# A change to a kernel

A Trainium2 kernel in raw Bass. Each change is traced through the code before it is run; then its result is given, and at the end why.

## The inputs

From the reference program:

~~~python
D_MODEL = 1024
BATCH = 1
SEQ = 512
DEPTH = 1
MLSTM_HEADS = 4
MLSTM_HEAD_DIM = D_MODEL // MLSTM_HEADS
MLSTM_WIDTH = MLSTM_HEADS * MLSTM_HEAD_DIM
MLSTM_CONV = 4
MLSTM_CHUNK = 128
ATTN_GROUPS = ((128, 1), (512, 4), (2048, 16))
ATTN_HEADS_PER_GROUP = 8
ATTN_HEAD_DIM = 64
ATTN_N_GROUPS = len(ATTN_GROUPS)
ATTN_HEADS = ATTN_N_GROUPS * ATTN_HEADS_PER_GROUP
ATTN_WIDTH = ATTN_HEADS * ATTN_HEAD_DIM
ATTN_OUT = ATTN_HEADS_PER_GROUP * ATTN_HEAD_DIM
ATTN_BLOCK = 128
N_BUCKETS = 32
MAX_DISTANCE = 2048
D_FF = -(-8 * D_MODEL // (3 * 256)) * 256
EPS = 1e-6
IN_SIZES = (MLSTM_WIDTH, MLSTM_WIDTH, MLSTM_WIDTH, 2 * MLSTM_HEADS, MLSTM_WIDTH,
            ATTN_WIDTH, ATTN_WIDTH, ATTN_WIDTH, 2 * D_MODEL)
IN_WIDTH = sum(IN_SIZES)
GLA_HEADS = 4
GLA_DK = 128
GLA_DV = 256
GLA_GATE_RANK = 16
GLA_TAU = 16.0
GLA_CHUNK = 64
NSA_HEADS = 8
NSA_GROUPS = 2
NSA_REP = NSA_HEADS // NSA_GROUPS
NSA_DH = 64
NSA_CMP_LEN = 32
NSA_CMP_STRIDE = 16
NSA_SLC_LEN = 64
def setup_inputs(seed=0):
    out = dict(first_inputs(seed))
    for name, value in second_inputs(seed + 1).items():
        if name != "x":
            out[name + "_2"] = value
    return out
def setup_inputs(seed=0):
    import zlib
    import numpy as np
    out = dict(_drawn_inputs(seed))
    spreads = {}
    factors = {'conv_b': 5.586, 'mlstm_norm_g': 4.632, 'nsa_cmp_pe_k_2': 29.98, 'norm_ffn_g': 3.435}
    for name, (base, spread) in spreads.items():
        noise = np.random.default_rng([zlib.crc32(name.encode()), seed]).standard_normal(out[name].shape)
        drawn = base * np.exp(spread * noise) if base else spread * noise
        out[name] = jnp.asarray(drawn.astype(out[name].dtype))
    for name, factor in factors.items():
        out[name] = (out[name] * factor).astype(out[name].dtype)
    return out
~~~

## The kernel

This version passes the check below. Parts that the changes do not touch are left out, as marked.

~~~python
import itertools
import numpy as np
import concourse.bass as bass
from concourse import mybir
from contextlib import ExitStack
D = 1024
S = 512
DFF = 2816
NR = 3
NW = 3
FFN_PARTS = [(0, 8), (8, 16), (16, 22)]
LAST_K = 16
LAST_S = 384
# ... lines 14 to 36 left out
NCON = _at
# ... lines 38 to 45 left out
    def add(name, j, k0=0, k=8):
# ... lines 47 to 120 left out
UNITS = unit_order()
# ... lines 122 to 127 left out
OB = 5
# ... lines 129 to 131 left out
def unit_of(name, j=0, k0=0):
    return AT[(name, j, k0)]
# ... lines 134 to 141 left out
    slot, before, holder, h = {}, {}, [None] * (2 * NW), 0
    for i in range(len(UNITS)):
        p = pair_start(i)
        if UNITS[i][0] in ("if", "small2"):
# ... lines 146 to 157 left out
        for key, at, reader in chunks:
# ... lines 159 to 166 left out
    order, user, slot, before = list(range(NR)), {}, {}, {}
# ... lines 168 to 184 left out
    def next(self, *name):
        self.n += self.by
        self.named(*name)
        return self.sem, self.by
    def named(self, *name):
        assert self.reached.setdefault(name, (self.sem, self.n)) == (self.sem, self.n), name
# ... lines 191 to 193 left out
    def wait_ge(self, sem, value):
        if sem is not None and self.passed.get(id(sem), 0) < value:
            self.passed[id(sem)] = value
            self.eng.wait_ge(sem, value)
# ... lines 198 to 200 left out
class Order:
    def __init__(self):
        self.ring, self.taken, self.turn = [0, 1, 2, 3], 0, 0
        self.holder, self.bank, self.before, self.later = {}, {}, {}, []
        self.turns_apart, self.gates_held, self.fresh, self.steps = False, True, None, []
    def hold(self, bank, *key):
        self.bank[key], self.before[key] = bank, self.holder.get(bank)
        self.holder[bank] = key
    def sum_bank(self, *key):
        self.hold(self.ring[self.taken % len(self.ring)], *key)
        self.taken += 1
    def turn_bank(self, *key):
        self.hold(6 + self.turn % 2, *key)
        self.turn += 1
    def none(self, *a):
        pass
    hi_products = lo_products = none
    activate = start = load = split = products = evict = after = fold = spread = mean = norm_root = none
    conv_in = conv_on = ones = gates_1 = gates_log = gates_scan = gates_2 = bias_vector = store_vectors = gate_columns = none
    load_max = add_diagonal = scores = weights = numerators = normed = gated = split_ya = none
    enter_attention = load_bias = attention_scores = attention_softmax = attention_turn = attention_out = none
    choose_strips = unfold = shares = split_yb = enter_ffn = two_means = two_roots = enter_gla = log_sigmoids = log_sigmoids_log = log_sigmoids_end = none
    decay = decay_exp = final_norm = gla_scores = gla_updates = gla_states = gla_outs = gla_scaled = gla_gated = none
    split_yg = compress_load = compress_blocks = compress = compress_out = none
# ... lines 225 to 230 stand in the diff
    chunk_add = chunk_hi = chunk_lo = forms_x = forms = forms_hi = forms_lo = none
    enter_last = last_products = last_evict = last_fold = last_factor = last_norm = last_add = last_out = none
    x_tokens = o_tokens = tok_products = tok_square = tok_gain = tok_root = tok_final = tok_out = none
class Fill:
    def __init__(self, e, work, points):
        self.e, self.work, self.points = e, list(work), points
        self.total, self.q, self.acc, self.done = 4 * sum(isinstance(x, int) for x in self.work), 0, 0, 0
# ... lines 238 to 317 left out
def ahead(e, i):
    if i + 2 < len(UNITS):
        e.split(i + 2)
    settle(e)
    decays_on(e)
    if i + 5 < len(UNITS):
        e.load(i + 5)
def quarter(e, i, q):
    if q == 0:
        ahead(e, i)
        e.sum_bank("sum", i)
    e.products(i, range(2 * q, 2 * q + 2))
    if q % 2:
        flush(e, not e.turns_apart)
# ... lines 332 to 335 left out
    if UNITS[i][0] in PARTS or UNITS[i][:1] + UNITS[i][2:3] == ("down", 16):
        e.later.append(("unit", i, 1))
def unit(e, i):
# ... lines 339 to 361 left out
def lead(e, a, norm, last=True):
# ... lines 363 to 380 left out
    ahead(e, b)
    quarter(e, c, 0)
    quarter(e, c, 1)
    e.norm_root(norm)
    evict(e, a)
    flush_all(e)
    evict(e, b)
    quarter(e, c, 2)
    quarter(e, c, 3)
    if last:
# ... lines 391 to 417 stand in the diff
    flush_all(e)
    evict(e, b)
    quarter(e, d, 3)
    evict(e, c)
    evict(e, d)
def lead_two(e, a):
    b, c, d = a + 1, a + 2, a + 3
    ahead(e, a)
    for i in (a, b, c):
        e.sum_bank("sum", i)
    e.hold(4, "small")
# ... lines 429 to 440 left out
    for norm in ("n3", "n4"):
# ... lines 442 to 535 left out
    e.ring = [0, 1]
    at = 9
# ... lines 538 to 580 left out
    at, e.turns_apart = unit_of("qa", 1), True
# ... lines 582 to 633 left out
    e.ring = [0, 1, 2, 3]
# ... lines 635 to 640 left out
    e.ring = [0, 1]
# ... lines 642 to 645 left out
    e.ring = [0, 1, 2, 3]
# ... lines 647 to 654 left out
    at = unit_of("gate" + sfx)
# ... lines 656 to 785 left out
    at = unit_of("small2")
# ... lines 787 to 807 left out
    e.ring = [0, 1]
# ... lines 809 to 856 left out
def nsa(e):
    e.enter_nsa()
    at = unit_of("mg")
# ... lines 860 to 919 left out
    out(items[-1])
    e.split_yn(3)
    e.rest_yn(3)
    fill.drain(True)
    e.ring = [0, 1, 2, 3]
    for j in range(8):
# ... lines 926 to 951 stand in the diff
    attention(e)
# ... lines 953 to 959 stand in the diff
    e.finish()
def build(nc, xT_d, wst_d, con_d, col_d, relb_d, oh_d, wa2_d, w1_d, w2_d, out_d, scr_d, mx_d):
    f32 = mybir.dt.float32
    r32 = mybir.dt.float32r
    i32 = mybir.dt.int32
    ALU = mybir.AluOpType
    ACT = mybir.ActivationFunctionType
    AX = mybir.AxisListType.X
    with ExitStack() as ctx:
        def sb(name, shape, dt=f32):
            return ctx.enter_context(nc.sbuf_tensor(name, shape, dt))
        XT = sb("XT", [128, 8, 512])
        H_at = -(-nc.sbuf_base // 32) * 32
        HH = sb("HH", [128, 8, 512], r32)
        HL = sb("HL", [128, 8, 512], r32)
        AH = sb("AH", [128, 8, 512], r32)
        AL = sb("AL", [128, 8, 512], r32)
        RAW = sb("RAW", [128, NR, 1024])
        WH = sb("WH", [128, NW, 1024], r32)
        WL = sb("WL", [128, NW, 1024], r32)
# ... lines 980 to 983 left out
        PS = ctx.enter_context(nc.psum_tensor("PS", [128, 8, 512], f32))
# ... lines 985 to 987 left out
        RC = sb("RC", [128, 16])
# ... lines 989 to 994 left out
        def at(*name):
            return reached[name] if counted else reached.get(name, (None, 0))
        counted = False
        unit_sum = signal("unit_sum")
# ... lines 999 to 1002 left out
        bank_read = signal("bank_read")
        pe_done = {n: signal("pe_" + n) for n in ("norm", "mlstm", "attn", "gla", "nsa")}
        act_done = {n: signal("act_" + n) for n in ("norm", "mlstm", "attn", "ffn", "gla", "nsa")}
        dve_done = {n: signal("dve_" + n) for n in ("norm", "mlstm", "attn", "ffn", "gla", "nsa")}
        pool_done = {n: signal("pool_" + n) for n in ("norm", "mlstm", "ffn", "gla")}
# ... lines 1008 to 1016 left out
        V = A = T = G = S = Mute()
        def f(ap):
            return ap.bitcast(f32)
        def col(name, j=0, p0=0, p1=128, n=1):
            return COL[p0:p1, COLS[name] + j:COLS[name] + j + n]
        def con(name, a=0, b=None, p0=0, p1=128):
            n = {"ident": 128, "big": 128, "mean": 1, "ba": 512, "bc": 124, "m01": 124, "glam": 128,
                 "unfold": 128, "strip": 4, "residue": 4}[name]
            return C[p0:p1, CON[name] + a:CON[name] + (n if b is None else b)]
        def ident(n=128):
            return con("ident", 0, n, 0, n)
# ... lines 1028 to 1048 left out
        def spread_column(x, n=128):
            return bass.AP(x.tensor, x.offset, [list(x.ap[0]), [0, n]])
# ... lines 1051 to 1096 left out
        NM3 = MGN[:, 0:4096].rearrange("p (j t) -> p j t", j=8)
        SN3 = MGN[:, 4096:8192].rearrange("p (j t) -> p j t", j=8)
# ... lines 1099 to 1108 left out
        def weight(X, i, k):
            o = W_SLOT[i, None] * 512 + k * 128
            return X[:, o // 1024, o % 1024:o % 1024 + 128]
# ... lines 1112 to 1138 left out
        TMP = {"post2": parts(nsa_at + 8192, 512, 512, 512, 512)}
        SRC = {"post2": NM3}
        ON_DVE = {"post2": (0, 1)}
# ... lines 1142 to 1178 left out
            return 0 if b else 128
        def last_square(j):
            return SUMS["last"][1 + j % 3 if j else 0]
        def sums(name, n):
            if name == "n1":
                return SUMS[name][n]
            if name == "n5":
# ... lines 1186 to 1191 stand in the diff
            name, j, k0, nk = UNITS[i]
            if name == "vm":
                return (vm1 if j % 2 else yf_m), heads_of(hv[j // 2 % 2])[:, :, j % 2 * 128:j % 2 * 128 + 128]
            if name == "va":
                g, hp = j // 4, j % 4
                o = (3 * g + 2) * 512
# ... lines 1198 to 1203 left out
        class Sync(Order):
# ... lines 1205 to 1218 left out
            def load(s, i):
                name, j, k0, nk = UNITS[i]
                if name == "small2":
                    sp.wait_ge(*at("prod", unit_of("up", 20), 6))
                    S.dma_start(WS, wst_d[i, :, 0:624]).then_inc(*small_in.next("small"))
                    return
                for key in R_BEFORE[i]:
                    sp.wait_ge(*at(*key))
                d = S.dma_start(raw(i)[:, 0:nk * 128], wst_d[i, :, 0:nk * 128])
                d.then_inc(*raw_in[R_SLOT[i]].next("raw", i))
# ... lines 1229 to 1244 left out
            def load_bias(s, hp):
                if hp > 1:
                    sp.wait_ge(*at("free", "qk", hp - 2, 3, 0))
                for i in (0, 1):
                    for g, a, n in ((2, 0, 128), (1, 128, 128), (0, 256, 256)):
                        src = bass.AP(scr_d.tensor, scr_d.offset + (g * 32 + 2 * hp + i) * 384, [[1, 128], [1, n]])
                        d = S.dma_start(BI[hp % 2][:, 512 * i + a:512 * i + a + n], src)
                        d.then_inc(*bias_in[hp % 2].next("bias", hp, i, g))
# ... lines 1253 to 1264 left out
            def enter_last(s):
                sp.wait_ge(*at("unit", unit_of("down2", 7, 0)))
                for d in (0, 1):
                    S.dma_start(GB[d], wst_d[len(UNITS), :, 512 * d:512 * d + 512]).then_inc(*gain_in.next("gain", d))
            def last_out(s, p):
# ... lines 1270 to 1272 left out
                S.dma_start(o, XT[:, 2 * p:2 * p + 2, 0:LAST_S]).then_inc(*out_done[0].next("out", p))
# ... lines 1274 to 1280 left out
        class Tensor(Order):
# ... lines 1282 to 1285 left out
            def keep_warm(s, n):
                pe.wait_ge(*at("free", *s.holder[4]))
                for _ in range(n):
                    T.matmul(PS[:, 4, 0:256], ident(), con("ba", 0, 256), start=True, stop=True)
            def free(s, *key):
                if s.before[key]:
                    pe.wait_ge(*at("free", *s.before[key]))
            def products(s, i, ks):
                name, j, k0, nk = UNITS[i]
                XH, XL, x = moving(name, k0)
                out = PS[:, s.bank["sum", i], :]
                for k in ks:
                    wh, wl = weight(WH, i, k), weight(WL, i, k)
                    if k == 0:
                        s.free("sum", i)
                        pe.wait_ge(*at("lo", i))
                    pe.wait_ge(*at(x, "lo", k))
                    T.matmul(out, wh, XH[:, k, :], start=k == 0, stop=False)
                    T.matmul(out, wh, XL[:, k, :], start=False, stop=False)
                    m = T.matmul(out, wl, XH[:, k, :], start=False, stop=k == nk - 1)
                    if k == nk - 1:
                        m.then_inc(*unit_sum.next("unit", i))
            def gates_products(s, r):
# ... lines 1309 to 1314 left out
                if r:
                    t.then_inc(*pe_done["mlstm"].next("gates", "sum"))
            def small_products(s, r):
# ... lines 1318 to 1325 left out
                if r == 3:
                    t.then_inc(*pe_done["gla"].next("small", "sum"))
            def small_select(s, i):
# ... lines 1329 to 1331 left out
                t.then_inc(*unit_sum.next("unit", i))
            def gates_select(s):
# ... lines 1334 to 1336 left out
                t.then_inc(*unit_sum.next("unit", 2))
            def hi_products(s, i, k):
                name, j, k0, nk = UNITS[i]
                XH, XL, x = moving(name, k0)
                out = PS[:, s.bank["sum", i], :]
                if k == 0:
                    s.free("sum", i)
                    pe.wait_ge(*at("lo", i))
# ... lines 1345 to 1350 stand in the diff
                pe.wait_ge(*at(x, "lo", k))
                T.matmul(PS[:, s.bank["sum", i], :], weight(WH, i, k), XL[:, k, :], start=False, stop=False)
            def pair_products(s, sfx, i, c):
                key, o = {0: (("sum_z", i), 0), 1: (("sum", i), 0), 2: (("sum", i + 1), 256), 3: (("sum", i + 1), 0),
                          4: (("sum_z", i), 256), 5: (("sum", i), 256), 6: (("sum_w", i), 0)}[c]
                out = PS[:, s.bank[key], o:o + 256]
                if c in (0, 1, 2, 6):
# ... lines 1358 to 1360 left out
                pe.wait_ge(*at("lo", i, c))
                wh, wl = chunk(WH, i, c), chunk(WL, i, c)
                for m in range(4):
                    pe.wait_ge(*at("forms", "lo", sfx, m, 0))
                    pe.wait_ge(*at("forms", "lo", sfx, m, 1))
# ... lines 1366 to 1370 left out
                t.then_inc(*unit_sum.next("prod", i, c))
            def fold(s, norm):
                b = s.bank["fold", norm]
                s.free("fold", norm)
                pe.wait_ge(*at("con"))
                for n in two_sums(norm):
                    pe.wait_ge(*(at("sq", norm, 7, 0) if n else at("acc", norm, 6 if len(two_sums(norm)) > 1 else 7)))
                    src = sums(norm, n)
                    for q in range(4):
                        if n == 7 and q == 2:
                            pe.wait_ge(*at("sq", norm, 7))
                        t = T.matmul(PS[:, b, q:q + 1], src[:, q * 128:(q + 1) * 128], con("mean", 0, 1),
                                     start=n + q == 0, stop=n == two_sums(norm)[-1] and q == 3)
                t.then_inc(*pe_done["norm"].next("folded", norm))
            def mean(s, norm):
                b, ns = s.bank["mean", norm], two_sums(norm)
                s.free("mean", norm)
                pe.wait_ge(*at("con"))
                for n in ns:
                    pe.wait_ge(*(at("sq", norm, 7) if n else at("acc", norm, 6 if len(ns) > 1 else 7)))
                    t = T.matmul(PS[:, b, :], spread_column(con("mean", 0, 1)), sums(norm, n), start=n == 0,
                                 stop=n == ns[-1])
                t.then_inc(*pe_done["norm"].next("mean", norm))
            def spread(s, norm, what="spread", c=0, root=None):
                b = s.bank[what, norm]
                s.free(what, norm)
                pe.wait_ge(*at("con"))
                pe.wait_ge(*at(*(root or ("root", norm))))
                for q in range(4):
                    t = T.transpose(PS[:, b, q * 128:(q + 1) * 128], spread_column(RC[:, c + q:c + q + 1]), ident())
                t.then_inc(*pe_done["norm"].next(what, norm))
            def post_factor(s, name):
                s.spread(name, "factor")
            def last_products(s, j, ks):
                out = PS[:, s.bank["last", j], 0:LAST_S]
                s.free("last", j)
                for k in ks:
                    pe.wait_ge(*at("lo", unit_of("last2", 3 * (j // 4) + k // 2, LAST_K)))
                    pe.wait_ge(*at("f216", "lo", k))
# ... lines 1410 to 1413 left out
                m.then_inc(*unit_sum.next("last", j))
# ... lines 1415 to 1427 left out
            def tok_products(s, d, ks):
                out = PS[:, s.bank["tok", d], :]
                for k in ks:
# ... lines 1431 to 1435 left out
                    if k == 5:
                        m.then_inc(*unit_sum.next("tok", d))
# ... lines 1438 to 1708 left out
        class Scalar(Order):
# ... lines 1710 to 1739 left out
            def split(s, i):
                n = UNITS[i][3] * 128
                if UNITS[i][0] == "small2":
                    return
                act.wait_ge(*at("raw", i))
                for key in W_BEFORE[i, None]:
                    act.wait_ge(*at(*key))
                t = A.activation(whole(WH, i, n), raw(i)[:, 0:n], ACT.Copy, scale=1.0)
                t.then_inc(*weight_hi.next("hi", i))
# ... lines 1749 to 1776 left out
            def mean(s, norm):
# ... lines 1778 to 1879 left out
            def scores(s, h, blocks):
# ... lines 1881 to 1886 left out
                for t_ in range(4):
                    n, o, bias = 512 - 128 * t_, wo[t_], acol[:, 4 * t_ + h:4 * t_ + h + 1]
# ... lines 1889 to 1965 left out
            def split_yg(s, h):
                for j in (0, 1):
                    act.wait_ge(*at("free", "on", h, j))
                    t = A.activation(HH[:, 2 * h + j, :], yf[j], ACT.Copy, scale=1.0)
                    t.then_inc(*act_done["gla"].next("yg", "hi", 2 * h + j))
# ... lines 1971 to 1983 left out
            def few_scores(s, it):
# ... lines 1985 to 1988 left out
                A.activation(QNH[i % 2], NQ[i], ACT.Copy, scale=1.0).then_inc(*act_done["nsa"].next("q_hi", i))
# ... lines 1990 to 2007 left out
            def split_yn(s, j):
                act.wait_ge(*at("free", "npv", j))
                act.wait_ge(*at("unit", unit_of("pg", 7)))
                t = A.activation(HH[:, j, :], NQ[j], ACT.Copy, scale=1.0)
                t.then_inc(*act_done["nsa"].next("yn", "hi", j))
            def post_factor(s, name):
                act.wait_ge(*at("folded", name))
                t = A.activation(RC[:, 4:8], PS[:, s.bank["fold", name], 0:4], ACT.Sqrt, bias=col("eps"))
                t.then_inc(*act_done["norm"].next("free", "fold", name))
            def enter_last(s):
                A.activation(RC[:, 15:16], RC[:, 12:13], ACT.Sqrt)
            def last_fold(s):
                act.wait_ge(*at("folded", "last"))
                t = A.activation(RC[:, 4:7], PS[:, s.bank["last_fold",], 0:3], ACT.Sqrt, bias=col("eps"))
                t.then_inc(*act_done["norm"].next("free", "last_fold"))
            def tok_root(s):
                act.wait_ge(*at("tok_bias"))
# ... lines 2025 to 2030 stand in the diff
                    s.scaled_hi("h4", HH, j, XT[:, j, :], col("fpre2", j))
                    t = A.activation(SN3[:, j, :], XT[:, j, :], ACT.Square, scale=1.0)
                    t.then_inc(*act_done["norm"].next("sq", "n5", j))
            def last_evict(s, j):
                act.wait_ge(*at("free", "last", j))
                if j > 3:
                    act.wait_ge(*at("acc", "last", j - 3))
                t = A.activation(last_square(j), OT2[:, j, 0:LAST_S], ACT.Square)
                t.then_inc(*act_done["norm"].next("sq", "last", j))
            def x_tokens(s, d):
                act.wait_ge(*at("x_tok", d))
                t = A.activation(XTK[d], PS[:, s.bank["x_tok", d], :], ACT.Copy, scale=1.0)
                t.then_inc(*act_done["norm"].next("free", "x_tok", d))
            def tok_square(s, d):
                act.wait_ge(*at("tok", d))
                t = A.activation(SQT[d], PS[:, s.bank["tok", d], :], ACT.Square, accum_out=TS[:, d:d + 1])
                t.then_inc(*act_done["norm"].next("sq", "tok", d))
# ... lines 2048 to 2051 left out
        class Vector(Order):
            def start(s):
                V.memset(RC[:, 12:13], 0.0).then_inc(*dve_done["norm"].next("awake"))
                V.memset(VT[:, :], 0.0).then_inc(*dve_done["norm"].next("warm_tile"))
                dve.wait_ge(*at("col"))
                V.tensor_tensor(GG, COL[:, COLS["final_g"]:COLS["final_g"] + 8], GG, ALU.mult).then_inc(
                    *dve_done["norm"].next("gg"))
                for j in range(8):
# ... lines 2060 to 2063 left out
                    elif j % 2:
                        for n in (j - 2, j - 1) if j < 7 else (5, 6, 7):
                            dve.wait_ge(*at("sq", "n1", n))
                            if n > 1:
                                dve.wait_ge(*at("acc", "n1", n - 1))
                            t = V.tensor_tensor(sums("n1", 0), sums("n1", 0), sums("n1", n), ALU.add)
                            t.then_inc(*dve_done["norm"].next("acc", "n1", n))
                V.memset(xc[:, 0:4], 0.0).then_inc(*dve_done["mlstm"].next("conv_start"))
            def scaled_lo(s, x, XH, XL, j, src, g):
                dve.wait_ge(*at(x, "hi", j))
                t = V.scalar_tensor_tensor(out=XL[:, j, :], in0=src, scalar=g, in1=f(XH[:, j, :]), op0=ALU.mult,
                                           op1=ALU.subtract)
                t.then_inc(*dve_done["norm"].next(x, "lo", j))
            def rest_of(s, x, XH, XL, j, src):
                dve.wait_ge(*at(x, "hi", j))
                t = V.tensor_tensor(XL[:, j, :], src, f(XH[:, j, :]), ALU.subtract)
                t.then_inc(*dve_done["norm"].next(x, "lo", j))
            def split(s, i):
                n = UNITS[i][3] * 128
                if lo_on_pool(i):
                    return
                if UNITS[i][0] == "small2":
                    dve.wait_ge(*at("small"))
                    w = WS[:, 0:512].rearrange("p (k c) -> p k c", k=8)
                    t = V.tensor_tensor(w, w, wide(GG, 64), ALU.mult)
                    t.then_inc(*dve_done["gla"].next("small", "scaled"))
                    return
                dve.wait_ge(*at("raw", i))
                dve.wait_ge(*at("hi", i))
                t = V.tensor_tensor(whole(WL, i, n), raw(i)[:, 0:n], f(whole(WH, i, n)), ALU.subtract)
                t.then_inc(*weight_lo.next("lo", i))
            def chunk_add(s, i, c):
# ... lines 2096 to 2101 left out
                elif c == 4:
                    dve.wait_ge(*at("added", i, 2))
                    dve.wait_ge(*at("lo", i, 0))
                    t = V.tensor_tensor(r1[:, 0:512], r1[:, 0:512], r2[:, 0:512], ALU.subtract)
                elif c == 5:
                    dve.wait_ge(*at("added", i, 4))
                    dve.wait_ge(*at("lo", i, 1))
                    t = V.tensor_tensor(r1[:, 512:1024], r1[:, 512:1024], r1[:, 0:512], ALU.add)
                else:
                    dve.wait_ge(*at("added", i, 4))
                    dve.wait_ge(*at("lo", i, 3))
                    t = V.tensor_tensor(r2[:, 512:1024], r2[:, 512:1024], r1[:, 0:512], ALU.add)
                t.then_inc(*dve_done["ffn"].next("added", i, c))
            def chunk_lo(s, i, c):
# ... lines 2116 to 2119 left out
                dve.wait_ge(*at("hi", i, c))
# ... lines 2121 to 2163 left out
                    t = V.tensor_tensor(KEPT[:, 256:512], PS[:, s.bank["sum", i + 1], 256:512], HELD, ALU.add)
# ... lines 2165 to 2182 left out
            def fold(s, norm):
                dve.wait_ge(*at("free", "fold", norm))
                V.reciprocal(RC[:, 0:4], RC[:, 4:8]).then_inc(*dve_done["norm"].next("root", norm))
            def two_means(s):
                dve.wait_ge(*at("mean", "n3"))
                t = V.tensor_scalar(R1, PS[:, s.bank["mean", "n3"], :], EPS, None, ALU.add, ALU.bypass)
# ... lines 2189 to 2193 left out
                t = V.scalar_tensor_tensor(out=RB, in0=R1, scalar=EPS, in1=PS[:, s.bank["mean", "n4"], :], op0=ALU.mult,
                                           op1=ALU.add)
                t.then_inc(*dve_done["norm"].next("both_means"))
                dve_done["norm"].named("free", "mean", "n4")
            def behind_root(s, norm):
                dve.wait_ge(*at("root", norm))
            def post_sum(s, ns):
                for n in ns:
                    dve.wait_ge(*at("sq", "n5", n))
                    if n > 1:
                        dve.wait_ge(*at("acc", "n5", n - 1))
                    V.tensor_tensor(SN3[:, 0, :], SN3[:, 0, :], SN3[:, n, :], ALU.add).then_inc(
                        *dve_done["norm"].next("acc", "n5", n))
# ... lines 2207 to 2644 left out
            def enter_nsa(s):
                dve.wait_ge(*at("yg", "lo", 7))
# ... lines 2647 to 2662 left out
            def nsa_scale(s, it):
# ... lines 2664 to 2667 left out
                V.reciprocal(l, l).then_inc(*dve_done["nsa"].next("inverse", it))
# ... lines 2669 to 2675 left out
            def few_softmax(s, it):
# ... lines 2677 to 2686 left out
                V.tensor_tensor(S3, S3, wide(few_max, 31), ALU.subtract).then_inc(
# ... lines 2688 to 2690 left out
                V.tensor_tensor(QNL[i], NQ[i], f(QNH[i % 2]), ALU.subtract).then_inc(
                    *dve_done["nsa"].next("q_lo", i))
            def few_scale(s, it):
# ... lines 2694 to 2698 left out
                V.reciprocal(few_sum, few_sum).then_inc(*dve_done["nsa"].next("inverse", it))
# ... lines 2700 to 2708 left out
                V.tensor_tensor(S3, S3, wide(few_sum, 31), ALU.mult).then_inc(
                    *dve_done["nsa"].next("p_scaled", it))
            def nsa_turn(s, it, hd):
                n = len(it[2]) * (it[1] + 1) * 128
                if hd == 1:
                    dve.wait_ge(*at("p_turned", it, hd))
                    t = V.tensor_copy(NPT[:, 512:512 + n], PS[:, s.bank["nturn", it, hd], 0:n])
# ... lines 2716 to 2721 stand in the diff
                    dve.wait_ge(*at("x", name, j - 4))
                t = V.scalar_tensor_tensor(out=TMP[name][j % 4], in0=SRC[name][:, j, :], scalar=col(name, j),
                                           in1=PS[:, s.bank["factor", name], :], op0=ALU.mult, op1=ALU.mult)
                t.then_inc(*dve_done["norm"].next("post", name, j))
                if j == 7:
                    dve_done["norm"].named("free", "factor", name)
            def post_next(s, name, j):
                if name == "post2":
                    dve.wait_ge(*at("x", name, j))
                    s.scaled_lo("h4", HH, HL, j, XT[:, j, :], col("fpre2", j))
            def last_evict(s, j):
# ... lines 2733 to 2736 left out
                t.then_inc(*bank_read.next("free", "last", j))
            def last_fold(s):
                dve.wait_ge(*at("sq", "last", 7))
                dve.wait_ge(*at("acc", "last", 6))
                acc = last_square(0)
                t = V.tensor_tensor(acc, acc, last_square(7), ALU.add)
                t.then_inc(*dve_done["norm"].next("acc", "last", 7))
                dve.wait_ge(*at("free", "last_fold"))
                V.reciprocal(RC[:, 0:3], RC[:, 4:7]).then_inc(*dve_done["norm"].next("root", "last"))
            def last_norm(s, j):
# ... lines 2747 to 2750 left out
                t.then_inc(*dve_done["norm"].next("post", "last", j))
            def last_add(s, j):
                if j > 5:
                    x = XT[:, j, 0:LAST_S]
                    dve.wait_ge(*at("post", "last", j))
                    t = V.tensor_tensor(x, x, LT[j], ALU.add)
                    t.then_inc(*dve_done["norm"].next("x", "last", j))
            def tok_gain(s, d):
                dve.wait_ge(*at("sq", "tok", d))
# ... lines 2760 to 2765 left out
            def tok_root(s):
                dve.wait_ge(*at("tok_sqrt"))
                V.reciprocal(TS[:, 4:5], TS[:, 3:4]).then_inc(*dve_done["norm"].next("root", "tok"))
            def tok_final(s, d):
                dve.wait_ge(*at("root", "tok"))
# ... lines 2771 to 2775 left out
            def post_add(s, name, j):
                if j in ON_DVE[name]:
                    dve.wait_ge(*at("post", name, j))
                    V.tensor_tensor(XT[:, j, :], XT[:, j, :], TMP[name][j % 4], ALU.add).then_inc(
                        *dve_done["norm"].next("x", name, j))
        class Pool(Order):
            def start(s):
                G.memset(r3, 1.0).then_inc(*pool_done["mlstm"].next("gate_one"))
                pool.wait_ge(*at("col"))
# ... lines 2785 to 2787 left out
                t.then_inc(*pool_done["mlstm"].next("gates", "scaled"))
            def add_up(s, norm, n):
                if n in two_sums(norm):
                    return
                acc = sums(norm, 0)
                pool.wait_ge(*at("sq", norm, n))
                if n > 1:
                    pool.wait_ge(*at("acc", norm, n - 1))
                t = G.tensor_tensor(acc, acc, sums(norm, n), ALU.add)
                t.then_inc(*pool_done["norm"].next("acc", norm, n))
            def split(s, i):
                n = UNITS[i][3] * 128
                if not lo_on_pool(i):
                    return
                pool.wait_ge(*at("raw", i))
                pool.wait_ge(*at("hi", i))
                t = G.tensor_tensor(whole(WL, i, n), raw(i)[:, 0:n], f(whole(WH, i, n)), ALU.subtract)
                t.then_inc(*weight_lo_pool.next("lo", i))
            def chunk_lo(s, i, c):
# ... lines 2807 to 2810 left out
                pool.wait_ge(*at("hi", i, c))
                t = G.tensor_tensor(chunk(WL, i, c), raw_chunk(i, c), f(chunk(WH, i, c)), ALU.subtract)
                t.then_inc(*weight_lo_pool.next("lo", i, c))
            def forms_lo(s, sfx, m):
                a = 1792 * m
                pool.wait_ge(*at("forms", "hi", sfx, m))
                t = G.tensor_tensor(TL[sfx][:, a + 1024:a + 1792], TF[:, 1024:1792],
                                    f(TH[sfx][:, a + 1024:a + 1792]), ALU.subtract)
                t.then_inc(*pool_done["ffn"].next("forms", "lo", sfx, m, 1))
# ... lines 2820 to 2824 left out
            def evict(s, i):
# ... lines 2826 to 2828 left out
                elif name in ("gate", "gate2"):
# ... lines 2830 to 2832 left out
                    t.then_inc(*pool_done["ffn"].next("silu2", i))
                elif name == "gk":
# ... lines 2835 to 2837 left out
                    G.tensor_tensor(kd, kx, EKD[j % 2], ALU.mult).then_inc(*pool_done["gla"].next("kd", j))
            def rms(s, dst, src, scale, done, *name):
                G.tensor_scalar(dst, src, scale, EPS, ALU.mult, ALU.add).then_inc(*done.next(*name, "mean"))
                pool.wait_ge(*at(*name, "mean"))
                G.tensor_tensor(dst, dst, col("nhalf", 0, n=dst.shape[1]), ALU.pow).then_inc(*done.next(*name))
# ... lines 2843 to 2848 left out
            def last_evict(s, j):
                if 0 < j < 7:
                    pool.wait_ge(*at("sq", "last", j))
                    if j > 1:
                        pool.wait_ge(*at("acc", "last", j - 1))
                    acc = last_square(0)
                    G.tensor_tensor(acc, acc, last_square(j), ALU.add).then_inc(*pool_done["norm"].next("acc", "last", j))
            def last_add(s, j):
                if j < 6:
                    x = XT[:, j, 0:LAST_S]
                    pool.wait_ge(*at("post", "last", j))
                    t = G.tensor_tensor(x, x, LT[j], ALU.add)
                    t.then_inc(*pool_done["norm"].next("x", "last", j))
            def post_add(s, name, j):
                if j not in ON_DVE[name]:
# ... lines 2864 to 2869 stand in the diff
        for x in signals:
            x.n = 0
        counted = True
        V, A, T, G, S = nc.vector, nc.scalar, nc.tensor, nc.gpsimd, nc.sync
        sp, act, pool, dve, pe = Waits(S), Waits(A), Waits(G), Waits(V), Waits(T)
        block = ctx.enter_context(nc.Block())
        @block.sync
# ... lines 2877 to 2890 left out
def constant_tables():
    con = np.zeros((128, NCON), np.float32)
# ... lines 2893 to 3006 left out
def kernel(**inputs):
# ... lines 3008 to 3010 left out
    con, oh = constant_tables()
# ... lines 3012 to 3039 left out
    first = y[:, 0:n].reshape(128, 8, LAST_S).transpose(2, 1, 0).reshape(LAST_S, D)
    return np.ascontiguousarray(np.concatenate([first, y[:, n:4096]]))[None]
~~~

## The check

Each version is built for the chip and then run in the instruction-level simulator with its race detector on. The run must end, and the outputs must be finite and agree with the reference within bounds. A version can fail by a data race, a semaphore race, a deadlock, NaN or inf, wrong values, a read of memory that it has not written, or a refusal by the build. The simulator fills memory that was never written with NaN and refuses most reads of bytes that still belong to an earlier tile. The race detector takes semaphore waits and drains, with what follows from them, as order. Queue order serves between TensorE's matmuls and transposes, except in the row-tile case below; on another engine it does not order a compute instruction's write after an earlier compute instruction's read, whatever the distance. It also counts as data races, when nothing orders them, two engines on one PSUM bank and 32-partition quadrant, reads included; two matmuls from different row tiles of one tiling mode into one bank and quadrant; and two Pool instructions in which different Q7 cores both read or both write the same 16 partitions, the cores being counted from each operand's start partition. A wait on an engine's compute instruction covers its earlier compute instructions. Most reads of SBUF or PSUM bytes last written under another tensor's name are refused, padding included.

## Change 1, to the kernel above

~~~diff
--- before.py
+++ after.py
@@ -225,6 +225,8 @@
     enter_nsa = nsa_scores = nsa_softmax = nsa_scale = nsa_turn = nsa_out = none
     nsa_exp = few_exp = attention_exp = rest_yb = none
     few_scores = few_softmax = few_scale = few_turn = few_out = keep_yn = split_yn = rest_yn = none
+    half_products = half_evict = half_fold = half_factor = half_norm = half_add = half_next = none
+    half_hi = half_lo = weights_hi = weights_lo = none
     post_factor = post_norm = post_next = post_add = post_sum = behind_root = finish = none
     small_products = small_evict = small_select = keep_warm = gates_products = gates_evict = gates_select = none
     pair_products = pair_keep = pair_held = pair_add = pair_silu = pair_hi = pair_lo = none
@@ -391,27 +393,14 @@
         evict(e, c)
 def lead_post(e, a):
     b, c, d = a + 1, a + 2, a + 3
-    for i in (a, b, c):
-        e.sum_bank("sum", i)
-    for k in range(4):
-        for i in (a, b, c):
-            e.hi_products(i, k)
-        for i in (a, b, c):
-            e.lo_products(i, k)
-    for k in (4, 5):
-        for i in (a, b, c):
-            e.products(i, (k,))
-    e.products(a, (6, 7))
-    e.post_sum((1, 2, 3))
+    e.post_sum((1, 2))
     ahead(e, b)
-    e.post_sum((4, 5, 6, 7))
-    e.products(b, (6, 7))
-    e.products(c, (6, 7))
+    e.post_sum((3, 4, 5, 6, 7))
     ahead(e, c)
     quarter(e, d, 0)
-    quarter(e, d, 1)
     e.turn_bank("mean", "n5")
     e.mean("n5")
+    quarter(e, d, 1)
     quarter(e, d, 2)
     e.norm_root("n5")
     evict(e, a)
@@ -926,26 +915,73 @@
         unit(e, unit_of("pn", j))
     flush_all(e)
     first_two(e, unit_of("out2", 0))
-    for j in range(2, 8):
+    for j in range(2, 6):
         unit(e, unit_of("out2", j))
 def post(e, name):
-    e.turn_bank("fold", name)
-    e.fold(name)
-    e.behind_root(name)
-    ahead(e, unit_of("gate2"))
-    e.keep_warm(1)
-    e.turn_bank("factor", name)
-    e.post_factor(name)
-    e.keep_warm(5)
-    for j in range(8):
-        e.post_norm(name, j)
-        if j > 2:
-            e.post_next(name, j - 2)
-        e.post_add(name, j)
-        if j == 1:
-            e.post_next(name, 0)
-    e.post_next(name, 6)
-    e.post_next(name, 7)
+    u, v, g = unit_of("out2", 6), unit_of("out2", 7), unit_of("gate2")
+    ahead(e, u)
+    e.sum_bank("sum", u)
+    e.half_products(u, 0, range(8))
+    e.half_evict(u, 0)
+    e.sum_bank("sum", v)
+    e.half_products(v, 0, range(8))
+    e.half_evict(v, 0)
+    e.load(v + 5)
+    e.ring = [0, 1, 2, 3, 4, OB]
+    e.taken = 6
+    e.hold(6, "fold", name, 0)
+    e.hold(7, "factor", name, 0)
+    e.half_products(u, 1, range(3))
+    e.half_fold(name, 0)
+    e.half_products(u, 1, range(3, 6))
+    e.half_factor(name, 0)
+    e.half_products(u, 1, range(6, 8))
+    e.half_products(v, 1, range(8))
+    e.hold(6, "fold", name, 1)
+    e.hold(6, "factor", name, 1)
+    for j in range(10):
+        if j < 8:
+            e.half_norm(name, j, 0)
+            e.half_add(name, j, 0)
+        if j > 1:
+            e.half_next(name, j - 2, 0)
+        if j == 3:
+            e.half_evict(u, 1)
+            e.weights_hi(g + 1)
+        if j == 4:
+            e.weights_lo(g + 1)
+        if j == 6:
+            e.half_evict(v, 1)
+            e.weights_hi(g + 2)
+    lead_halves(e, g, name)
+    e.load(g + 5)
+    e.weights_lo(g + 2)
+    for j in range(10):
+        if j < 8:
+            e.half_norm(name, j, 1)
+            e.half_add(name, j, 1)
+        if j > 1:
+            e.half_next(name, j - 2, 1)
+def lead_halves(e, a, name):
+    b, c = a + 1, a + 2
+    for i in (a, b, c):
+        e.sum_bank("sum", i)
+    for k in range(8):
+        for i in (a, b):
+            e.half_hi(i, k, 0)
+        for i in (a, b):
+            e.half_lo(i, k, 0)
+        if k == 0:
+            e.half_fold(name, 1)
+        if k == 2:
+            e.half_factor(name, 1)
+    for k in range(8):
+        e.half_hi(c, k, 0)
+        e.half_lo(c, k, 0)
+    for i in (a, b, c):
+        for k in range(8):
+            e.half_hi(i, k, 1)
+            e.half_lo(i, k, 1)
 def program(e):
     e.start()
     mlstm(e)
@@ -953,7 +989,6 @@
     ffn(e, "", "n2")
     gla(e)
     nsa(e)
-    e.ring = [0, 1, 2, 3, 4, OB]
     post(e, "post2")
     ffn(e, "2", "n5")
     last(e)
@@ -1186,6 +1221,8 @@
                 return SN3[:, 0, :]
             a, b, acc = SUMS[name]
             return acc if n == 0 else (a, b)[n % 2]
+        def half(h):
+            return slice(256 * h, 256 * h + 256)
         def two_sums(norm):
             return (0, 7) if norm == "post2" else (0,)
         def unit_tokens(i):
@@ -1345,6 +1382,49 @@
                 pe.wait_ge(*at(x, "hi", k))
                 T.matmul(out, weight(WH, i, k), XH[:, k, :], start=k == 0, stop=False)
                 T.matmul(out, weight(WL, i, k), XH[:, k, :], start=False, stop=False)
+            def half_products(s, i, h, ks):
+                out = PS[:, s.bank["sum", i], half(h)]
+                for k in ks:
+                    if k == 0 and h == 0:
+                        s.free("sum", i)
+                        pe.wait_ge(*at("lo", i))
+                    pe.wait_ge(*at("mt2", "lo", k))
+                    T.matmul(out, weight(WH, i, k), AH[:, k, half(h)], start=k == 0, stop=False)
+                    T.matmul(out, weight(WH, i, k), AL[:, k, half(h)], start=False, stop=False)
+                    m = T.matmul(out, weight(WL, i, k), AH[:, k, half(h)], start=False, stop=k == 7)
+                    if k == 7:
+                        m.then_inc(*(unit_sum.next("unit", i) if h else unit_sum.next("half", i)))
+            def half_fold(s, name, h):
+                b = s.bank["fold", name, h]
+                s.free("fold", name, h)
+                pe.wait_ge(*at("con"))
+                for n in (0, 7):
+                    pe.wait_ge(*(at("sq", name, 7, h) if n else at("acc", name, 6, h)))
+                    for q in (2 * h, 2 * h + 1):
+                        t = T.matmul(PS[:, b, q:q + 1], sums(name, n)[:, q * 128:(q + 1) * 128], con("mean", 0, 1),
+                                     start=n + q == 2 * h, stop=n == 7 and q == 2 * h + 1)
+                t.then_inc(*pe_done["norm"].next("folded", name, h))
+            def half_factor(s, name, h):
+                b = s.bank["factor", name, h]
+                s.free("factor", name, h)
+                pe.wait_ge(*at("root", name, h))
+                for q in (2 * h, 2 * h + 1):
+                    t = T.transpose(PS[:, b, q * 128:(q + 1) * 128], spread_column(RC[:, q:q + 1]), ident())
+                t.then_inc(*pe_done["norm"].next("factor", name, h))
+            def half_hi(s, i, k, h):
+                out = PS[:, s.bank["sum", i], half(h)]
+                if k == 0 and h == 0:
+                    s.free("sum", i)
+                    pe.wait_ge(*at("lo", i))
+                pe.wait_ge(*(at("h4", "hi", k) if h else at("h4", "first hi", k)))
+                T.matmul(out, weight(WH, i, k), HH[:, k, half(h)], start=k == 0, stop=False)
+                T.matmul(out, weight(WL, i, k), HH[:, k, half(h)], start=False, stop=False)
+            def half_lo(s, i, k, h):
+                pe.wait_ge(*(at("h4", "lo", k) if h else at("h4", "first lo", k)))
+                m = T.matmul(PS[:, s.bank["sum", i], half(h)], weight(WH, i, k), HL[:, k, half(h)], start=False,
+                             stop=k == 7)
+                if k == 7:
+                    m.then_inc(*(unit_sum.next("unit", i) if h else unit_sum.next("half", i)))
             def lo_products(s, i, k):
                 name, j, k0, nk = UNITS[i]
                 XH, XL, x = moving(name, k0)
@@ -2025,6 +2105,28 @@
                 act.wait_ge(*at("sq", "tok", 1))
                 t = A.activation(TS[:, 3:4], TS[:, 1:2], ACT.Sqrt, bias=TS[:, 2:3], scale=1.0 / D)
                 t.then_inc(*act_done["norm"].next("tok_sqrt"))
+            def half_evict(s, i, h):
+                j = UNITS[i][1]
+                act.wait_ge(*(at("unit", i) if h else at("half", i)))
+                act.wait_ge(*at("acc", "post2", j - 2))
+                t = A.activation(sums("post2", j)[:, half(h)], PS[:, s.bank["sum", i], half(h)], ACT.Square)
+                t.then_inc(*act_done["norm"].next("sq", "post2", j, h))
+                if j == 6 and h == 0:
+                    A.activation(RC[:, 15:16], RC[:, 12:13], ACT.Sqrt)
+            def half_fold(s, name, h):
+                act.wait_ge(*at("folded", name, h))
+                q = slice(2 * h, 2 * h + 2)
+                t = A.activation(RC[:, 4 + 2 * h:6 + 2 * h], PS[:, s.bank["fold", name, h], q], ACT.Sqrt, bias=col("eps"))
+                t.then_inc(*act_done["norm"].next("free", "fold", name, h))
+            def weights_hi(s, i):
+                s.split(i)
+            def half_next(s, name, j, h):
+                act.wait_ge(*at("x", name, j, h))
+                t = A.activation(HH[:, j, half(h)], XT[:, j, half(h)], ACT.Copy, scale=col("fpre2", j))
+                t.then_inc(*act_done["norm"].next("h4", "hi" if h else "first hi", j))
+                if h:
+                    t = A.activation(SN3[:, j, :], XT[:, j, :], ACT.Square, scale=1.0)
+                    t.then_inc(*act_done["norm"].next("sq", "n5", j))
             def post_next(s, name, j):
                 if name == "post2":
                     act.wait_ge(*at("x", name, j))
@@ -2716,6 +2818,38 @@
                     t.then_inc(*dve_done["nsa"].next("free", "nturn", it, hd))
             def rest_yn(s, j):
                 s.rest_of("yn", HH, HL, j, NQ[j])
+            def half_evict(s, i, h):
+                j = UNITS[i][1]
+                dve.wait_ge(*at("sq", "post2", j, h))
+                t = V.tensor_copy(NM3[:, j, half(h)], PS[:, s.bank["sum", i], half(h)])
+                t.then_inc(*(bank_read.next("free", "sum", i) if h else bank_read.next("copied", i)))
+            def half_fold(s, name, h):
+                dve.wait_ge(*at("free", "fold", name, h))
+                t = V.reciprocal(RC[:, 2 * h:2 * h + 2], RC[:, 4 + 2 * h:6 + 2 * h])
+                t.then_inc(*dve_done["norm"].next("root", name, h))
+            def weights_lo(s, i):
+                s.split(i)
+            def half_norm(s, name, j, h):
+                dve.wait_ge(*at("factor", name, h))
+                if j > 3:
+                    dve.wait_ge(*at("x", name, j - 4, h))
+                t = V.scalar_tensor_tensor(out=TMP[name][j % 4][:, half(h)], in0=NM3[:, j, half(h)], scalar=col(name, j),
+                                           in1=PS[:, s.bank["factor", name, h], half(h)], op0=ALU.mult, op1=ALU.mult)
+                t.then_inc(*dve_done["norm"].next("post", name, j, h))
+                if j == 7:
+                    dve_done["norm"].named("free", "factor", name, h)
+            def half_add(s, name, j, h):
+                if j in ON_DVE[name]:
+                    dve.wait_ge(*at("post", name, j, h))
+                    x = XT[:, j, half(h)]
+                    t = V.tensor_tensor(x, x, TMP[name][j % 4][:, half(h)], ALU.add)
+                    t.then_inc(*dve_done["norm"].next("x", name, j, h))
+            def half_next(s, name, j, h):
+                dve.wait_ge(*at("x", name, j, h))
+                dve.wait_ge(*(at("h4", "hi", j) if h else at("h4", "first hi", j)))
+                t = V.scalar_tensor_tensor(out=HL[:, j, half(h)], in0=XT[:, j, half(h)], scalar=col("fpre2", j),
+                                           in1=f(HH[:, j, half(h)]), op0=ALU.mult, op1=ALU.subtract)
+                t.then_inc(*dve_done["norm"].next("h4", "lo" if h else "first lo", j))
             def post_norm(s, name, j):
                 dve.wait_ge(*at("factor", name))
                 if j > 3:
@@ -2864,6 +2998,21 @@
                     pool.wait_ge(*at("post", name, j))
                     G.tensor_tensor(XT[:, j, :], XT[:, j, :], TMP[name][j % 4], ALU.add).then_inc(
                         *pool_done["norm"].next("x", name, j))
+            def half_evict(s, i, h):
+                if UNITS[i][1] == 6:
+                    acc = sums("post2", 0)[:, half(h)]
+                    pool.wait_ge(*at("sq", "post2", 6, h))
+                    pool.wait_ge(*at("acc", "post2", 5))
+                    t = G.tensor_tensor(acc, acc, sums("post2", 6)[:, half(h)], ALU.add)
+                    t.then_inc(*pool_done["norm"].next("acc", "post2", 6, h))
+            def weights_lo(s, i):
+                s.split(i)
+            def half_add(s, name, j, h):
+                if j not in ON_DVE[name]:
+                    pool.wait_ge(*at("post", name, j, h))
+                    x = XT[:, j, half(h)]
+                    t = G.tensor_tensor(x, x, TMP[name][j % 4][:, half(h)], ALU.add)
+                    t.then_inc(*pool_done["norm"].next("x", name, j, h))
         sp = pe = act = dve = pool = Waits(Mute())
         for engine in (Sync, Tensor, Scalar, Vector, Pool):
             program(engine())
~~~

### Trace

1. The diff, hunk by hunk.
 - Order: no-op names are added for the `half_*` and `weights_*` steps.
 - `lead_post`: the products of a, b, c go; `post_sum` is regrouped; `mean("n5")` moves before `quarter(e, d, 1)`.
 - `nsa`, `post`, `lead_halves`: out2 units 6 and 7 (u, v) are computed in token halves 0:256 and 256:512. Banks 6 and 7 carry fold and factor. The ring of six is set inside `post`, with `taken = 6`.
 - `program`: the ring line goes.
 - `half(h)`: a 256-column slice.
 - Tensor: `half_products`, `half_fold`, `half_factor`, `half_hi`, `half_lo`, on PSUM banks, AH/AL, HH/HL, RC.
 - Scalar: `half_evict` (Square from PSUM), `half_fold`, `weights_hi`, `half_next`.
 - Vector: `half_evict` (copy PSUM to NM3), `half_fold`, `weights_lo`, norm, add, next.
 - Pool: `half_evict` (acc add), `weights_lo`, `half_add`.

2. Lead products. `lead_post` no longer takes banks for a, b, c. `lead_halves` does, with the ring at six and `taken = 6`, so a, b, c get banks 0, 1, 2. Half 0 runs k = 0..7, then half 1 runs k = 0..7. Is half 0 damaged by half 1's `start=k == 0`? By the Trainium skill's PSUM page, `first_mm` clears written bits over the whole 2 KiB bank but leaves the data. Half 0 is already complete when half 1 starts and receives no more adds, so its sums stand. The same holds for u and v: each finishes half 0 before half 1 starts. This closes.

3. Weights and loads. `ahead(e, u)` splits u+2 = g and loads u+5. Then `e.load(v + 5)` and `weights_hi`/`weights_lo` of g+1, then g+2, stand in for `ahead(v)` and `ahead(g)`; `e.load(g + 5)` follows. `ahead(b)` in `lead_post` continues with g+3 and g+6. No unit is missed or loaded twice. PE's first `half_hi(b, 0, 0)` needs `("lo", g+1)`, produced by `weights_lo` in trip j = 4. Unit c needs g+2, whose lo part comes after the first j loop. Neither producer needs a later PE step, unless W_BEFORE names one; those lines are left out.

4. Cycle check on the factor. PE `half_fold(name, 0)` waits `("acc","post2",6,0)` from Pool and `("sq","post2",7,0)` from ACT; both come from half-0 evictions issued before it. ACT's Sqrt, the DVE reciprocal and PE `half_factor` follow in order. For h = 1, `half_evict(u, 1)` and `half_evict(v, 1)` lie in trips j = 3 and 6, and PE has by then issued both units' half 1. No cycle appears.

5. Same-engine reads on DVE. `half_norm(6, 0)` reads NM3 written by DVE's own `half_evict(u, 0)`. It waits `("factor", name, 0)`; PE reached that after `("root", name, 0)`, a later DVE instruction, so the copy is covered. `half_add` waits `post`. `half_next` waits `x` and hi. For h = 1 the root comes after both copies. This closes.

6. Old HH/HL contents. `half_next` overwrites HH, which the earlier pn products read. Its wait on `x` goes back through `post` and `factor` to a PE instruction later than those products. This closes.

7. Banks 6 and 7. `hold(6, "fold", name, 1)` has predecessor fold 0, and `hold(6, "factor", name, 1)` has fold 1; both are freed by ACT's `("free","fold",name,h)`, awaited through `s.free`. Factor 0 in bank 7 stays there while DVE reads it, and fold 1 uses bank 6. `("free","factor",name,h)` is named at j = 7 for the later `mean`. This closes.

8. Banks of u and v between halves. The PE order is u half 0 (k 0..7), v half 0, u half 1 (k 0..2), `half_fold(name, 0)`, u half 1 (k 3..5), `half_factor(name, 0)`, u half 1 (k 6, 7), then v half 1. After u half 0, `m.then_inc(... unit_sum.next("half", i))` releases the readers:
 - ACT: `act.wait_ge(... at("half", i))`, then Square from `PS[:, s.bank["sum", i], half(h)]`.
 - DVE: waits `("sq","post2",6,0)`, then `V.tensor_copy(NM3[:, j, half(h)], PS[...])`, incrementing `bank_read.next("copied", i)`.
 Both read columns 0:256 of u's bank. u half 1 writes columns 256:512 of that same bank, on all partitions. What makes PE wait for those reads?

9. Waits before u half 1's first matmul. The condition `if k == 0 and h == 0` skips `s.free` and the `lo` wait when h = 1. Only `pe.wait_ge(*at("mt2", "lo", k))` is left, and that was already satisfied for half 0. Nothing printed waits on `("copied", i)`.

10. Could v half 0 supply the order indirectly? At k = 0 it waits `s.free("sum", v)`, the release of the previous holder of v's bank. With the ring `[0, 1, 2, 3]` of the out2 units, that is the unit four takings earlier, out2 unit 3, whose eviction belongs to the earlier unit loop. It also waits `("lo", v)`, a weight split made one unit ahead, not after `half_evict(u, 0)`. Neither follows u's half-0 reads. The roughly 24 matmuls of v give time, not order.

11. The next PE waits come too late for u. `half_fold(name, 0)` waits on `sq` 7, which covers ACT's Square of u, and `half_factor` waits the DVE root, which covers the copies. Both follow u half 1's k = 0..2, nine matmuls in all. v half 1 comes after `half_factor`, so v is ordered; only u is exposed.

12. Is it a fault when the columns are disjoint? The Trainium skill's PSUM page says a TensorE write and a ScalarE or VectorE read in one bank and quadrant collide at disjoint columns too, and asks for guards by bank and quadrant. The check likewise counts two engines on one bank and quadrant. The unordered pairs are PE against ACT's Square and PE against DVE's copy.

13. Remaining places. Half accumulators: PE reads acc columns 0:256 while Pool adds columns 256:512, so the bytes are disjoint. RC 0:2 and 2:4, and 4:6 and 6:8, are separate. Pool's operands are all SBUF, and the DVE `half_norm` takes one PSUM tensor input. Nothing else fails in the printed lines.

14. Forecast: the first fault is u's bank, written by half 1 while the half-0 reads by ScalarE and VectorE are unordered with it. The absence of a wait is fixed by the code on every schedule, so the race detector should report a PSUM bank conflict.

Verdict before the run: it fails with a data race (chance of passing: 6 in 100).

### Result

The version failed with a data race.

~~~text
PsumBankConflict: PSUM bank conflict (core 0): PE WRITE(PS) and the earlier DVE READ(PS) both use PSUM bank 2, partitions 0-31, and nothing orders them: the earlier instruction is DVE instruction #1481 and engine PE is only synchronized with DVE instructions through #1478.
Prior Instruction I-6805 : DVE TensorCopy wait:S[act_norm]>=87 out=[dt.float32@AR_set+11264:[[20224, 128], [1, 256]]] in=[dt.float32@PS_set+1024:[[4096, 128], [1, 256]]]  update:S[bank_read]++1
Current Instruction I-16516 :  PE Matmult out=[dt.float32@PS_set+1280:[[4096, 128], [1, 256]]] in=[dt.float32r@AH_set+256:[[4096, 128], [1, 256]], dt.float32r@WH_set:[[3072, 128], [1, 128]]] start_tensor_calc=True stop_tensor_calc=False tile_size=(128, 128) tile_position=(0, 0) 
~~~

## Trying a fix

Steps 8 to 11 found this: PE's matmul at `AH_set+256` starts u's half 1 in bank 2 (`PS_set+1280`) while DVE copy #1481 reads `PS_set+1024`, PE being synchronized only through #1478. PE needs `("copied", i)`, which also covers ACT's Square; v gets the same wait.

~~~diff
--- before.py
+++ after.py
@@ -1389,4 +1389,6 @@
                         s.free("sum", i)
                         pe.wait_ge(*at("lo", i))
+                    if k == 0 and h == 1:
+                        pe.wait_ge(*at("copied", i))
                     pe.wait_ge(*at("mt2", "lo", k))
                     T.matmul(out, weight(WH, i, k), AH[:, k, half(h)], start=k == 0, stop=False)
~~~

The copy waits for ACT's Square, so `("copied", i)` orders both half-0 readers before half 1. Both wait only on half 0 and earlier sums, and both stand before half 1 in program order, so no cycle arises. No semaphore count changes. `lead_halves` has no read between its halves, and banks 6 and 7 wait through `s.free`. What remains is a second fault resting on left-out lines, such as buffer overlaps. Chance of passing: 82 in 100.

The patched version passed the check.

The pass confirms that a wait on `("copied", i)` removes the bank conflict and brings no deadlock in the check; the patched version was not run on a chip. It cures the fault by real order between the copy and half 1. It gives up the overlap of u's half 1 with u's half-0 reads. For v it adds no order, since `half_factor` already places v's half 1 after v's half-0 reads. The message names no unit, but v's half 1 comes after the root wait, which covers both copies, so the unordered write is u's.

## Why change 1 failed

The rule that decides the case is the check's: two engines may not use one PSUM bank and 32-partition quadrant unordered, reads included, whatever the columns. Before the change, out2 units 6 and 7 went through `unit` like units 2 to 5. Each unit's sum was likely evicted only when complete (those lines are left out), and `s.free` guarded the bank's next holder.

The Trainium skill's PSUM page says a TensorE write overlapping such a read, even at disjoint columns, raises `PSUM_COLLISION`, and the reader mostly gets wrong data. A chip is thus exposed whenever the two meet; v's 24 matmuls may hide it (not run).

The trace in hindsight. The forecast was right. Steps 8 to 11 decided it. Step 11's nine matmuls are those before `half_fold`, whose wait covers ACT's Square; nine more of u's half 1 run before `half_factor`, whose root wait is the first to cover DVE's copy, so eighteen are exposed to that copy. The result confirms the DVE pair.

Step 10 is false in "a weight split made one unit ahead": `ahead(e, i)` calls `e.split(i + 2)`, so v is split two units ahead, during out2 unit 5. Its conclusion still holds.

The PE against ACT Square pair of step 12 was not reported; by the printed waits it was unordered too, and the patched version orders it through the copy, which waits for the Square. Step 10's previous holder, "out2 unit 3", rests partly on the left-out `first_two` and `unit` lines. Step 3 leaves W_BEFORE open, since its lines are left out; the patched version's pass shows no deadlock there.

To carry over. When a change splits one accumulation into column halves that are evicted separately, check that the second half's first matmul is ordered after the first half's readers, by its own wait or an earlier one, or uses another bank, because PSUM conflicts go by bank and quadrant and not by column.
